# A change to a kernel

A Trainium2 kernel in raw Bass. Each change is traced through the code before it is run; then its result is given, and at the end why.

## The inputs

From the reference program:

~~~python
D_MODEL = 1024
BATCH = 1
SEQ = 512
DEPTH = 1
MIX_WIDTH = D_MODEL
ATT_WIDTH = MIX_WIDTH // 2
ATT_HEAD_DIM = 64
ATT_HEADS = ATT_WIDTH // ATT_HEAD_DIM
ROT_DIM = ATT_HEAD_DIM // 4
ROPE_THETA = 500000.0
MOBA_BLOCK = 256
MOBA_TOPK = 3
Q_CHUNK = 128
MLSTM_WIDTH = MIX_WIDTH - ATT_WIDTH
MLSTM_HEADS = 4
MLSTM_HEAD_DIM = MLSTM_WIDTH // MLSTM_HEADS
MLSTM_CHUNK = 64
CONV_WIDTH = 4
NORM_EPS = 1e-6
IN_SPLITS = (ATT_WIDTH,) * 4 + (MLSTM_WIDTH,) * 5 + (MLSTM_HEADS,) * 2
kernel_name = 'hybrid_moba_mlstm_block'
_drawn_inputs = setup_inputs
def setup_inputs(seed: int = 0) -> dict:
    key = jax.random.key(seed)
    ks = jax.random.split(key, 12)
    f32 = jnp.float32
    nrm = lambda k, shape: jax.random.normal(k, shape, f32)
    in_cols = sum(IN_SPLITS)
    return {
        'x': nrm(ks[0], (BATCH, SEQ, D_MODEL)),
        'pre_norm_g': 1.0 + 0.05 * nrm(ks[1], (DEPTH, D_MODEL)),
        'w_in': nrm(ks[2], (DEPTH, D_MODEL, in_cols)) * D_MODEL ** -0.5,
        'mlstm_i_bias': 0.1 * nrm(ks[3], (DEPTH, MLSTM_HEADS)),
        'mlstm_f_bias': jnp.linspace(3.0, 6.0, MLSTM_HEADS, dtype=f32)[None, :] + 0.01 * nrm(ks[4], (DEPTH, MLSTM_HEADS)),
        'conv_w': nrm(ks[5], (DEPTH, CONV_WIDTH, 2 * MLSTM_WIDTH)) * CONV_WIDTH ** -0.5,
        'conv_b': 0.01 * nrm(ks[6], (DEPTH, 2 * MLSTM_WIDTH)),
        'attn_out_g': 1.0 + 0.05 * nrm(ks[7], (DEPTH, ATT_WIDTH)),
        'mlstm_out_g': 1.0 + 0.05 * nrm(ks[8], (DEPTH, MLSTM_WIDTH)),
        'w_out': nrm(ks[9], (DEPTH, MIX_WIDTH, D_MODEL)) * MIX_WIDTH ** -0.5,
        'post_norm_g': 1.0 + 0.05 * nrm(ks[10], (DEPTH, D_MODEL)),
    }
def setup_inputs(seed=0):
    import zlib
    import numpy as np
    out = dict(_drawn_inputs(seed))
    spreads = {}
    factors = {'mlstm_i_bias': 200.0, 'conv_b': 8.0, 'mlstm_out_g': 12.237, 'attn_out_g': 3.435}
    for name, (base, spread) in spreads.items():
        noise = np.random.default_rng([zlib.crc32(name.encode()), seed]).standard_normal(out[name].shape)
        drawn = base * np.exp(spread * noise) if base else spread * noise
        out[name] = jnp.asarray(drawn.astype(out[name].dtype))
    for name, factor in factors.items():
        out[name] = (out[name] * factor).astype(out[name].dtype)
    return out
~~~

## The kernel

This version passes the check below. Parts that the changes do not touch are left out, as marked.

~~~python
from contextlib import ExitStack
import numpy as np
import concourse.bass as bass
from concourse import mybir
F32 = mybir.dt.float32
F32R = mybir.dt.float32r
ALU = mybir.AluOpType
ACT = mybir.ActivationFunctionType
P = 128
SEQ = 512
D = 1024
NT = SEQ // P
NK = D // P
AW = 512
AH, DH = 8, 64
MH, MD = 4, 128
MV = MD + 2
ROT = DH // 4
# ... lines 19 to 35 left out
S_MV, S_AZ, S_AK, S_AQ, S_AV, S_MZ, S_MO, S_OUT = 0, 12, 24, 36, 48, 56, 64, 72
S_Q = (8, 20, 32, 44)
S_QK = S_Q[0]
# ... lines 39 to 43 left out
X_OF = [c for c, (_k, _n) in enumerate(X_CHUNKS) for _ in range(_n)]
X_BEFORE = {0: 0, 1: 1, 2: 2, 3: 3, 4: 4, 5: 5}
WIDE_UNTIL = 4
FIRST_ON_POOL = S_MO
def by_blocks(n):
    return S_AK <= n < S_AK + NK or S_AQ <= n < S_AQ + NK
def on_pool(n):
# ... lines 51 to 57 stand in the diff
P_AT = [0, 512, 896, 1152]
NU = NT * AH
UNITS = [("mv", t) for t in range(NT)]
for _h, _g in enumerate(("az", "ak", "aq", "av")):
    UNITS += [("qk", 2 * _h), ("qk", 2 * _h + 1)] + [(_g, t) for t in range(NT)]
UNITS += [(_g, t) for _g in ("mz", "mo") for t in range(NT)]
UNIT_SLOT = {("mv", 3): 8, ("az", 3): S_AZ + 8, ("ak", 3): S_AK + 8, ("av", 3): S_AV + 8, ("aq", 3): S_AQ + 8,
             ("mz", 3): S_MZ + 8, ("mo", 3): S_MO + 8}
UNIT_SLOT.update({("qk", n): S_Q[n // 2] + 2 * (n % 2) + 2 for n in range(2 * MH)})
# ... lines 67 to 73 stand in the diff
FOURS_FROM = AH * (NT - 2)
EVENTS = {}
PRIORITY = ("mz", "mz_late", "z", "slot", "z_part", "part", "part_q", "q_out", "ya_half", "ya", "ya_sq", "ya_ms",
            "ya_gate", "y_sq", "y", "y_q_sq", "y_q", "y_fin", "y_end", "cut", "turn")
def _event(step, kind, *what):
    EVENTS.setdefault(step, []).append((kind, what))
for _n in range(2):
    _event(_n, "slot", LAST_SLOT + _n)
    _event(_n, "q_out", 2 + _n)
for _n in range(3):
    _event(_n, "cut", LAST_SLOT + AHEAD + 1 + _n)
for _t in range(NT):
    _event(1 + _t // 2, "mz" if _t >= 2 else "mz_late", _t)
PARTS = {2: 3, 3: 3, 4: 3, 5: 3}
PART_AT = [s for s in range(2, 16) for _ in range(PARTS.get(s, 2))]
OUT_CUTS = {0: 5, 1: 6, 2: 7, 3: 8, 12: 17, 13: 17, 14: 19, 15: 20}
for _n in range(NT):
    for _k in range(NK):
        _at = PART_AT[NK * _n + _k]
        _event(_at, "z_part", _n, _k)
        if _n == NT - 1:
            OUT_CUTS[4 + _k] = _at + 1
    _event(_at + 1, "z", _n)
for _n in sorted(OUT_CUTS):
    _event(OUT_CUTS[_n], "cut", S_OUT + _n)
# ... lines 99 to 102 left out
for _n, _turn in enumerate(TURNS):
# ... lines 104 to 111 left out
OUT_OF = {_out[:2]: _n for _n, _out in enumerate(OUT_ORDER)}
# ... lines 113 to 142 left out
        for kind, what in [e for e in EVENTS.get(s, ()) if e[0] in ("z_part", "part") and e[1][-1] == 0]:
# ... lines 144 to 156 left out
def build(nc, x, pre_g, w_in, i_bias, f_bias, conv_w, conv_b, attn_g, mlstm_g, w_out, post_g, rope, out):
    with ExitStack() as ctx:
        def sb(name, shape, dt=F32):
            return ctx.enter_context(nc.sbuf_tensor(name, shape, dt))
        def sem(name):
            return ctx.enter_context(nc.semaphore(name))
# ... lines 163 to 168 left out
        rarena = sb("rarena", [P, R_SIZE], F32R)
        silu_az = sb("silu_az", [P, NT, AW])
        gy = sb("gy", [P, 2, NT, AW])
        stage = sb("stage", [P, NT, AW])
        rbc = sb("rbc", [P, SEQ])
        gains = sb("gains", [P, AW])
# ... lines 175 to 178 left out
        rope_sb = sb("rope_sb", [P, NT, 2 * ROT])
# ... lines 180 to 188 left out
        rx = sb("rx", [P, NT])
# ... lines 190 to 212 left out
        bank = [ctx.enter_context(nc.psum_tensor(f"bank{i}", [P, 512], F32)) for i in range(8)]
        def f_part(at, *shape):
            n = int(np.prod(shape))
            v = farena[:, at:at + n]
            return v if len(shape) == 1 else v.rearrange("p (a b) -> p a b", a=shape[0]) if len(shape) == 2 \
                else v.rearrange("p (a b c) -> p a b c", a=shape[0], b=shape[1])
# ... lines 219 to 223 left out
        x_sb = f_part(F_X, NT, D)
        decay = [f_part(F_E + P_AT[j], SEQ - P * j) for j in range(NT)]
        upad = f_part(F_U, 2, 516)
        cacc = f_part(F_ACC, 2, SEQ)
        pm = f_part(F_PM, 2, SEQ)
        qk_hi = r_part(R_QK, 2, SEQ)
        qk_lo = r_part(R_QK + 2 * SEQ, 2, SEQ)
        mv = r_part(R_MV, NT * MH, 2 * MV)
        pm_hi = r_part(R_P, 1280)
        pm_lo = r_part(R_P + 1280, 1280)
        gate, ym = gy[:, 0], gy[:, 1]
        rows = [gy[0:16, i // 4, i % 4, :] for i in range(8)]
# ... lines 236 to 243 stand in the diff
        def by_head_order(ap):
            return ap.rearrange("p (h m j) -> p h m j", m=4, h=AH)
        post = stage[:, 0:2].rearrange("p a c -> p (a c)")
        tmp = stage[:, 2:4]
        sm = f_part(F_SM, 2, SEQ)
        prob = f_part(F_P, 2, SEQ)
        ya = f_part(F_YA, 2, AW)
        yb = f_part(F_Y, 2, D)
        quarter = [slice(AW, AW + AW // 2), slice(AW + AW // 2, D)]
        kT_hi = r_part(R_KT, 4, SEQ)
        kT_lo = r_part(R_KT + 4 * SEQ, 4, SEQ)
        v_hl = r_part(R_V, NT * AH, 2 * DH)
# ... lines 256 to 261 left out
        def out_home(n):
            pairs = r_part(R_OUT, 4, SEQ)
# ... lines 264 to 271 left out
            if n in (12, 14):
                at = (3 - n // 14) * AH
                return v_hl[:, at:at + 4], v_hl[:, at + 4:at + 8]
# ... lines 275 to 280 stand in the diff
        par_in = sem("par_in")
        wg_in = sem("wg_in")
        wg_clear = sem("wg_clear")
        rope_in = sem("rope_in")
# ... lines 285 to 296 left out
        ssx_done = sem("ssx_done")
        msx_done = sem("msx_done")
        rx_done = sem("rx_done")
        rbc_ps = sem("rbc_ps")
        rbc_done = sem("rbc_done")
# ... lines 302 to 337 left out
        mpv_ps = sem("mpv_ps")
# ... lines 339 to 348 left out
        az_gained = sem("az_gained")
# ... lines 350 to 354 left out
        turn_lo = sem("turn_lo")
        ym_gated = sem("ym_gated")
# ... lines 357 to 364 stand in the diff
        kt_lo = sem("kt_lo")
        v_hi_done = sem("v_hi_done")
        v_lo_done = sem("v_lo_done")
        qt_hi = sem("qt_hi")
        qt_lo = sem("qt_lo")
# ... lines 370 to 409 left out
        def store(sp, i):
            t = NT - 1 - i
            for c in range(2):
                cols = slice(c * AW, (c + 1) * AW)
                sp.wait_ge(out_ready, 2 * i + c + 1)
                sp.dma_start(out[0, t * P:(t + 1) * P, cols], xr[i][:, cols]).then_inc(out_done[i], 16)
        @block.sync
        def _(sp):
            x2 = x.rearrange("b s d -> (b s) d")
            def load_x(c):
# ... lines 420 to 432 stand in the diff
                    load_x(X_BEFORE[n])
                if n >= RAW:
                    low_done(sp, n - RAW)
# ... lines 436 to 442 left out
                sp.dma_start(dst, src).then_inc(raw_in[n % RAW], 16)
                if n == NK - 1:
                    sp.dma_start(wg_raw[:], w_in[0, :, MG:MG + 8].rearrange("(k p) c -> p k c", p=P)).then_inc(wg_in, 16)
                if n == S_QK + 6:
# ... lines 447 to 457 stand in the diff
            def load_residual(i):
                t = NT - 1 - i
                sp.dma_start(xr[i], x2[t * P:(t + 1) * P, :]).then_inc(xr_in[i], 16)
            sp.wait_ge(ym_gated, NT)
            load_residual(0)
            load_residual(1)
            sp.wait_ge(turn_ps, TURN_OF["ym", NT - 1] + 1)
            load_residual(2)
            load_residual(3)
            store(sp, 0)
            store(sp, 1)
            store(sp, 2)
            sp.wait_ge(out_ready, 2 * NT - 1)
            sp.dma_start(out[0, 0:P, 0:AW], xr[NT - 1][:, 0:AW]).then_inc(out_done[NT - 1], 16)
            sp.wait_ge(out_ready, 2 * NT + 1)
            sp.dma_start(out[0, 0:P, quarter[1]], xr[NT - 1][:, quarter[1]]).then_inc(out_done[NT - 1], 16)
            for i in range(NT):
                sp.wait_ge(out_done[i], 32 + 16 * (i == NT - 1))
        @block.gpsimd
        def _(g):
# ... lines 478 to 487 left out
            for q, bias in enumerate((i_bias, f_bias)):
                row = R_BIAS - R_AG + q
                g.dma_start(prow2[row:row + 1, :].rearrange("o (j h) -> o j h", h=MH),
                            bias.unsqueeze(1).to_broadcast([1, P // MH, MH])).then_inc(par2_in, 16)
# ... lines 492 to 499 left out
            g.affine_select(out=causal[:, SEQ - P:], in_=causal[:, SEQ - P:], compare_op=ALU.is_ge, fill=FAR, base=0,
# ... lines 501 to 504 left out
                            in_=rows[7].rearrange("p (t c) -> p t c", t=NT), compare_op=ALU.is_ge, fill=0.0,
                            base=3, pattern=[[4, NT], [0, P]], channel_multiplier=-1).then_inc(consts, 1)
# ... lines 507 to 517 stand in the diff
            g.wait_ge(msx_done, 1)
            rsqrt(rx[:], msx[:]).then_inc(rx_done, 1)
            g.wait_ge(gmax_done, 1)
# ... lines 521 to 524 left out
            def decay_rows(h):
                if h:
                    g.wait_ge(pm_done, NT * h)
                for j in range(NT):
                    g.dma_start(decay[j], g_dram[4 * j + h:4 * j + h + 1, j * P:].to_broadcast([P, SEQ - j * P]))\
                        .then_inc(g_back, 16)
            def decay_mask(h):
                g.wait_ge(g_back, 16 * NT * (h + 1))
                for j in range(NT):
                    v = decay[j][:, 0:P]
                    g.tensor_tensor(v, v, causalT[:], ALU.add).then_inc(g_masked, 1)
            def head_rsqrt(n):
                g.wait_ge(var_done, n + 1)
                rsqrt(vr[:], vs2[:]).then_inc(vr_done, 1)
# ... lines 539 to 551 left out
            decay_rows(0)
            decay_mask(0)
            for t in range(NT):
# ... lines 555 to 571 stand in the diff
                head_rsqrt(2 * h - 1)
            for b in range(S_MZ + 2, LAST_SLOT + 1):
                cut(b + AHEAD)
                if b == S_MZ + 3:
                    head_rsqrt(2 * MH - 2)
                if b == S_MZ + 5:
                    head_rsqrt(2 * MH - 1)
            def ym_gain(t):
                g.wait_ge(ym_done, 2 * MH)
                g.wait_ge(gain_in, 32)
                g.tensor_tensor(ym[:, t, :], ym[:, t, :], gains[:], ALU.mult).then_inc(ym_gained, 1)
            def ym_gate(n):
# ... lines 584 to 586 left out
                g.tensor_tensor(gate[:, t, :], gate[:, t, :], ym[:, t, :], ALU.mult).then_inc(gate_done, 1)
            def ya_norm(i):
# ... lines 589 to 591 left out
                g.tensor_tensor(yv, yv, rrec[:, AH * i:AH * i + AH].unsqueeze(2).to_broadcast([P, AH, DH]),
                                ALU.mult).then_inc(ya_done, 1)
# ... lines 594 to 611 left out
        def az_evac(a, t):
            projected(a, "az", t)
            a.wait_ge(ssx_done, NT)
            a.activation(silu_az[:, t, :], bank[t][:], ACT.Silu, scale=rx[:, t:t + 1]).then_inc(az_done, 1)
        def mz_evac(a, t):
# ... lines 617 to 619 left out
            a.activation(gate[:, t, :], bank[t][:], ACT.Tanh, scale=rx_half[:, t:t + 1]).then_inc(mz_done, 1)
        def z_evac(a, n):
# ... lines 622 to 627 left out
            a.activation(tmp[:, n % 2, :], shared("z", n)[:], ACT.Tanh, scale=rx_half[:, t:t + 1]).then_inc(z_done, 1)
        @block.scalar
        def _(a):
            def cut(n):
# ... lines 632 to 639 left out
                a.activation(hi, raw, ACT.Copy).then_inc(w_hi_done, 1)
# ... lines 641 to 645 left out
            def x_squares(t):
                if t:
                    a.wait_ge(ssx_done, t)
                for c in range(len(X_CHUNKS)):
                    a.wait_ge(x_in[c], 16)
                a.activation(silu_az[:, 0:2, :].rearrange("p a c -> p (a c)"), x_sb[:, t, :], ACT.Square, accum_out=ssx[:, t:t + 1]).then_inc(ssx_done, 1)
            def mv_high(t):
                projected(a, "mv", t)
                a.wait_ge(rx_done, 1)
                a.activation(mv[:, t * MH:(t + 1) * MH, 0:MD], bank[t][:].rearrange("p (h d) -> p h d", h=MH), ACT.Copy,
                             scale=rx[:, t:t + 1]).then_inc(mv_hi_done, 1)
# ... lines 657 to 673 left out
            a.activation(gate_low_rows, bank[7][P // 2:, :], ACT.Copy).then_inc(gate_split, 1)
# ... lines 675 to 679 left out
            a.activation(rows[1], rows[0], ACT.Exp, scale=-1.0).then_inc(expf_done, 1)
            a.activation(rows[6], gate_rows[0:16, :], ACT.Identity, bias=bcol[:, 0:1]).then_inc(igate_done, 1)
            def decays(h, j):
# ... lines 683 to 691 stand in the diff
                a.wait_ge(silu_done, n + 1)
                if n >= 2:
                    a.wait_ge(st_ps, NT * (n // 2))
                a.activation(qk_hi[:, n % 2, :], cacc[:, n % 2, :], ACT.Copy).then_inc(qk_hi_done, 1)
            def pm_high(h, j):
                n = h * NT + j
                w = SEQ - P * j
                a.wait_ge(pm_done, n + 1)
                if h:
# ... lines 701 to 718 stand in the diff
                k, t = turn_tile(n)
                a.wait_ge(turn_ps, n + 1)
                projected(a, "mo", NT - 1 - t)
                a.activation(xT_hi[:, k:k + 4, t * P:(t + 1) * P], bank[TURN_BANK][:].rearrange("p (k c) -> p k c", k=4),
                             ACT.Copy).then_inc(turn_hi, 1)
            for b in range(S_QK, LAST_SLOT + 1):
                if b == S_QK:
                    cut(b + AHEAD - 2)
                    cut(b + AHEAD - 1)
                if b == S_MZ + 1:
                    for t in range(NT):
                        v_copy(t)
                cut(b + AHEAD)
# ... lines 732 to 739 stand in the diff
                if b == ST_AT[0]:
                    a.wait_ge(aT_done, 1)
                    a.activation(emt[:], bank[7][:, 0:NT * P // 2].rearrange("p (t c) -> p t c", t=NT)[:, :, 32:32 + MH],
                                 ACT.Exp).then_inc(emt_done, 1)
                for h in range(MH):
# ... lines 745 to 751 left out
                            decays(h, 2 * c + 1)
                for c in range(2):
# ... lines 754 to 765 stand in the diff
                if m < 2:
                    a.wait_ge(mpv_ps, MH * NT)
                elif m == 2:
                    a.wait_ge(gate_ps, 1)
                elif m in (3, 15):
                    a.wait_ge(score_ps, AH)
                elif m == 12:
                    a.wait_ge(pv_ps, AH)
                elif m == 13:
                    a.wait_ge(score_ps, 2 * AH)
                elif m == 14:
                    a.wait_ge(pv_ps, 2 * AH)
                else:
                    a.wait_ge(w_used, S_MO + m - 4 + 1)
                a.activation(out_home(m)[0], blocks(w_raw[:, n % RAW, :]), ACT.Copy).then_inc(w_hi_done, 1)
# ... lines 781 to 793 left out
            def pt_high(u):
# ... lines 795 to 798 left out
                a.activation(pT[:, 2 * (u % 2), 0:n], bank[4 + u % 2][:, 0:n], ACT.Copy).then_inc(pt_hi, 1)
            for s in range(STEPS):
# ... lines 801 to 806 left out
                for kind, what in events:
                    if kind == "turn":
                        turn_high(*what)
                    elif kind == "cut" and what[0] < S_OUT:
# ... lines 811 to 815 left out
                for kind, what in events:
                    if kind == "mz_late":
                        mz_evac(a, *what)
                for kind, what in events:
                    i = what[0]
                    if kind == "q_out":
                        q_high(i)
                    elif kind == "ya_sq":
                        a.wait_ge(ya_done, i + 1)
                        junk_free()
                        squares["ya"] += 1
                        a.activation(gains[:], ya[:, i % 2, :], ACT.Square,
                                     accum_out=ssa[:, i:i + 1]).then_inc(ssa_done, 1)
                    elif kind == "y_sq":
# ... lines 830 to 834 left out
                        a.activation(gains[:], shared("y", n)[:], ACT.Square,
                                     accum_out=ssy[:, 2 * i + c:2 * i + c + 1]).then_inc(ssy_done, 1)
                    elif kind == "y_q_sq":
# ... lines 838 to 849 left out
        def _(v):
            links = [0]
            def link(ins):
                links[0] += 1
                ins.then_inc(vchain, 1)
                v.wait_ge(vchain, links[0])
# ... lines 856 to 897 left out
            v.wait_ge(ssx_done, NT)
            v.tensor_scalar(msx[:], ssx[:], 1.0 / D, EPS, ALU.mult, ALU.add).then_inc(msx_done, 1)
            v.wait_ge(rx_done, 1)
            v.tensor_scalar(rx_half[:], rx[:], 0.5, None, ALU.mult).then_inc(rx_half_done, 1)
            v.tensor_scalar(rx_fourth[:], rx[:], 0.25, None, ALU.mult).then_inc(rx_half_done, 1)
# ... lines 903 to 905 left out
            v.tensor_copy(rbc[:], bank[5][:]).then_inc(rbc_done, 1)
            v.wait_ge(rbc_done, 1)
# ... lines 908 to 911 left out
            v.tensor_tensor(gate_rows, gate_rows, rbc[0:P // 2, :], ALU.mult).then_inc(gate_sb, 1)
# ... lines 913 to 934 left out
            def conv_in(n):
                u = upad[:, n % 2, :]
                projected(v, "qk", n)
                v.wait_ge(rbc_done, 1)
                if n >= 2:
                    v.wait_ge(conv_done, n - 1)
                v.tensor_tensor(u[:, KCONV - 1:KCONV - 1 + SEQ], bank[4 + n % 2][:], rbc[:], ALU.mult).then_inc(u_done, 1)
            def conv(n):
# ... lines 943 to 950 left out
                for j in range(1, KCONV):
                    ins = v.scalar_tensor_tensor(out=acc, in0=u[:, j:j + SEQ], scalar=tap[j], in1=acc, op0=ALU.mult,
# ... lines 953 to 961 left out
            def weighted(h, j):
# ... lines 963 to 968 left out
                v.scalar_tensor_tensor(out=pm[:, n % 2, 0:w], in0=bank[6][:, 0:w], scalar=K_SCALE,
                                       in1=decay[j], op0=ALU.mult, op1=ALU.mult).then_inc(pm_done, 1)
            def pm_low(h, j):
# ... lines 972 to 974 left out
                part = (slice(None), slice(P_AT[j], P_AT[j] + w))
                v.tensor_tensor(pm_lo[part], pm[:, n % 2, 0:w], f32(pm_hi[part]), ALU.subtract).then_inc(pm_lo_done, 1)
# ... lines 977 to 983 left out
            def head_stats(n):
# ... lines 985 to 999 left out
                link(v.tensor_tensor(vs1[:], vs1[:], iden[:], ALU.mult))
                v.tensor_scalar(vs2[:], vs1[:], EPS, None, ALU.add).then_inc(var_done, 1)
                v.wait_ge(rx_half_done, 2)
                link(v.tensor_tensor(iden[:], iden[:], rx_fourth[:, t0:t0 + 2], ALU.mult))
            def head_norm(n):
# ... lines 1005 to 1007 left out
                link(v.tensor_tensor(hsc[:], vr[:], iden[:], ALU.mult))
                for q in range(2):
                    ins = v.tensor_scalar(ym[:, t0 + q, h * MD:(h + 1) * MD], pv[:, q, 0:MD], mva[:, q, 0:1],
                                          hsc[:, q:q + 1], ALU.subtract, ALU.mult)
# ... lines 1012 to 1029 stand in the diff
                v.wait_ge(kt_hi, m + 1)
                v.tensor_tensor(kT_lo[:, m, :], whole[:, m, :], f32(kT_hi[:, m, :]), ALU.subtract).then_inc(kt_lo, 1)
            def v_low(t):
                part = v_hl[:, t * AH:(t + 1) * AH]
                v.wait_ge(v_hi_done, t + 1)
                v.tensor_tensor(part[:, :, DH:], stage[:, t, :].rearrange("p (h d) -> p h d", h=AH),
                                f32(part[:, :, 0:DH]), ALU.subtract).then_inc(v_lo_done, 1)
            def q_low(m):
                v.wait_ge(qt_hi, m + 1)
                v.tensor_tensor(q_lo[:, m, :], whole[:, m, :], f32(q_hi[:, m, :]), ALU.subtract).then_inc(qt_lo, 1)
            for b in range(S_QK, LAST_SLOT + 1):
                if b == S_QK:
                    cut(b + AHEAD - 2)
                    cut(b + AHEAD - 1)
                if b - 2 in PE_ST:
                    weighted(*PE_ST[b - 2])
                for h in range(MH):
# ... lines 1047 to 1054 stand in the diff
                    head_norm(2 * PE_PV[b - 3][0] + PE_PV[b - 3][1] // 2)
                if b - 2 in PE_PV:
                    head_sum(*PE_PV[b - 2])
                cut(b + AHEAD)
                if b == S_QK:
                    gate_low()
                if b == S_QK + 1:
                    gate_sums()
                if b == S_QK + 2:
                    gate_maxima()
                if b == S_QK + 6:
# ... lines 1066 to 1068 left out
                for c in range(2):
                    for m in (2 * c, 2 * c + 1):
                        if b == S_AQ - 3 + (m > 0):
# ... lines 1072 to 1078 stand in the diff
                if b - 2 in PE_PV and PE_PV[b - 2][1] % 2 == 1:
                    head_stats(2 * PE_PV[b - 2][0] + PE_PV[b - 2][1] // 2)
                for h in range(MH):
# ... lines 1082 to 1085 left out
            def turn(n):
                k, t = turn_tile(n)
                part = (slice(None), slice(k, k + 4), slice(t * P, (t + 1) * P))
                v.wait_ge(turn_hi, n + 1)
                v.tensor_tensor(xT_lo[part], bank[TURN_BANK][:].rearrange("p (k c) -> p k c", k=4), f32(xT_hi[part]),
                                ALU.subtract).then_inc(turn_lo, 1)
            def mz_gate(t):
                v.wait_ge(mz_done, t + 1)
                v.scalar_tensor_tensor(out=gate[:, t, :], in0=gate[:, t, :], scalar=1.0, in1=bank[t][:], op0=ALU.add,
                                       op1=ALU.mult).then_inc(mz_gated, 1)
            def z_gate(n):
# ... lines 1097 to 1099 left out
                v.scalar_tensor_tensor(out=ym[:, t, :], in0=tmp[:, n % 2, :], scalar=1.0, in1=gate[:, t, :], op0=ALU.add,
                                       op1=ALU.mult).then_inc(ym_gated, 1)
            def ya_half(i, q):
                if i < NT - 1:
                    v.wait_ge(yt_ps, AH * i + 4 * q + 4)
                else:
                    v.wait_ge(pv_ps, AH * i + 4 * q + 4)
# ... lines 1107 to 1131 left out
            def ya_whole(i):
                if i == NT - 1:
                    v.wait_ge(prob_done, NU)
                    v.reciprocal(rrec[:, AH * i:AH * i + AH], rsum[:, AH * i:AH * i + AH]).then_inc(rrec_done, 1)
                ya_half(i, 1)
                if i < NT - 1:
                    v.reciprocal(rrec[:, AH * i:AH * i + AH], rsum[:, AH * i:AH * i + AH]).then_inc(rrec_done, 1)
# ... lines 1139 to 1143 left out
                v.tensor_tensor(yv, yv, rrec[:, AH * i:AH * i + AH].unsqueeze(2).to_broadcast([P, AH, DH]),
                                ALU.mult).then_inc(ya_done, 1)
            def ya_scale(i):
                v.wait_ge(ssa_done, i + 1)
                v.tensor_scalar(msa[:, i:i + 1], ssa[:, i:i + 1], 1.0 / AW, EPS, ALU.mult, ALU.add).then_inc(msa_done, 1)
            def ya_gate(i):
# ... lines 1150 to 1152 left out
                v.wait_ge(az_gained, NT)
                v.scalar_tensor_tensor(out=silu_az[:, t, :], in0=ya[:, i % 2, :], scalar=ra[:, i:i + 1],
                                       in1=silu_az[:, t, :], op0=ALU.mult, op1=ALU.mult).then_inc(ya_gated, 1)
            def y_gain(i, c):
# ... lines 1157 to 1161 left out
                v.tensor_tensor(yb[:, i % 2, cols], shared("y", n)[:], post[:, cols], ALU.mult).then_inc(y_done, 1)
            def y_quarter(q):
# ... lines 1164 to 1169 left out
                v.tensor_tensor(yb[:, i % 2, cols], bank[(5, 7)[q]][:, 0:AW // 2], post[:, cols],
                                ALU.mult).then_inc(yq_done, 1)
# ... lines 1172 to 1176 left out
            def y_mean(i):
                if i == NT - 1:
                    v.wait_ge(ssq_done, 2)
                    v.scalar_tensor_tensor(out=msy[:, i:i + 1], in0=ssq[:, 1:2], scalar=1.0 / D, in1=msy[:, i:i + 1],
                                           op0=ALU.mult, op1=ALU.add).then_inc(msy_done, 1)
# ... lines 1182 to 1186 left out
            def y_out(i, c):
# ... lines 1188 to 1193 left out
                for cols in quarter if (i, c) == (NT - 1, 1) else (cols,):
                    v.scalar_tensor_tensor(out=xr[i][:, cols], in0=yb[:, i % 2, cols], scalar=ry[:, i:i + 1],
                                           in1=xr[i][:, cols], op0=ALU.mult, op1=ALU.add).then_inc(out_ready, 1)
            for s in range(STEPS):
# ... lines 1198 to 1205 left out
                for kind, what in events:
                    if kind == "mz":
                        mz_gate(*what)
                    elif kind == "z":
                        z_gate(*what)
                if LAG_T <= s < NU + LAG_T:
                    pt_low(s - LAG_T)
                for kind, what in events:
                    if kind == "mz_late":
                        mz_gate(*what)
                for kind, what in events:
                    if kind == "q_out":
                        q_low(*what)
                    elif kind == "ya_half":
                        ya_half(*what, 0)
                    elif kind == "ya":
                        ya_whole(*what)
                    elif kind == "ya_ms":
                        ya_scale(*what)
                    elif kind == "ya_gate":
                        ya_gate(*what)
                    elif kind == "y":
                        y_gain(*what)
                    elif kind == "y_q":
                        y_quarter(*what)
                    elif kind == "y_fin" and what[0] < NT - 1:
                        y_mean(*what)
                    elif kind == "y_end":
                        y_out(*what)
        @block.tensor
        def _(pe):
# ... lines 1237 to 1304 left out
            def rx_rows():
                pe.wait_ge(rx_done, 1)
                pe.wait_ge(xt_lo, NK)
                for t in range(NT):
                    mm = pe.transpose(bank[5][:, t * P:(t + 1) * P], rx[:, t:t + 1].to_broadcast([P, P]), ident[:])
# ... lines 1310 to 1316 stand in the diff
                    mm = pe.transpose(bank[6][:, t * P:(t + 1) * P], rope_cols[q][:, t * P:(t + 1) * P], ident[:])
                mm.then_inc(rope_ps, 1)
# ... lines 1319 to 1325 left out
            def head_scores(h, j):
# ... lines 1327 to 1330 left out
                else:
                    pe.wait_ge(rope_rows_done, 2)
# ... lines 1333 to 1337 left out
            def head_values(h, t):
# ... lines 1339 to 1347 left out
                for j in range(t + 1):
                    w = slice(P_AT[j] + (t - j) * P, P_AT[j] + (t - j + 1) * P)
                    pe.matmul(o[:, 0:2 * MV], pm_hi[:, w], mv[:, j * MH + h, :], start=j == 0, stop=False)
                    mm = pe.matmul(o[:, 0:MV], pm_lo[:, w], mv[:, j * MH + h, 0:MV], start=False, stop=j == t)
# ... lines 1352 to 1358 left out
            keep_busy(3)
            for k in range(NK - 1):
# ... lines 1361 to 1367 stand in the diff
                if first:
                    if n == 0:
                        pe.wait_ge(xt_lo, NK)
                    elif n == 1:
                        pe.wait_ge(rbc_done, 1)
# ... lines 1373 to 1389 left out
            def mz_slot(b):
                by_slot(b, b - S_MZ, NK, x_part, lambda t: pe.wait_ge(v_raw, t + 1))
            for b in range(S_QK, LAST_SLOT):
                if b < S_MZ and (b - S_QK) % 12 < 4:
                    n = 2 * ((b - S_QK) // 12) + (b - S_QK) % 12 // 2
                    qk_slot(b, n, b % 2 == 0)
                elif b < S_AK:
                    by_slot(b, b - S_AZ, NK, x_part, lambda t: pe.wait_ge(mv_lo_done, t + 1))
                elif b < S_AQ:
                    by_block(b, b - S_AK, lambda m: pe.wait_ge(az_done, m + 1))
                elif b < S_AV:
                    by_block(b, b - S_AQ, lambda m: pe.wait_ge(kq_ready, m + 1))
                elif b < S_MZ:
# ... lines 1403 to 1409 stand in the diff
                mlstm(b)
            def shared_free(kind, n):
                before, m = SHARED[kind, n][1]
                pe.wait_ge({"mz": mz_gated, "z": z_done, "y": y_done, "pt": pt_lo}[before], m + 1)
            def z_part(n, k):
                t, slot = NT - 1 - n, S_MO + k
                if n == 0:
                    low_done(pe, slot)
                if k == 0:
                    shared_free("z", n)
                mm = product(shared("z", n)[:], *x_part(k, t), *w_part(slot), k == 0, k == NK - 1)
# ... lines 1421 to 1433 left out
            def turned(i, k):
                pe.wait_ge(turn_lo, TURN_OF["ym" if k < 4 else "ya", i] + 1)
            def out_part(i, c, k):
                n, slot = OUT_OF[i, c], S_OUT + NK * c + k
# ... lines 1438 to 1445 left out
            def out_quarter(q, k):
                slot = S_OUT + NK + k
# ... lines 1448 to 1458 left out
            def pair_scores(s):
                t, h = unit(s)
                n = (t + 1) * P
                pe.wait_ge(qt_lo, h // 2 + 1 if s < AH else 4)
                pe.wait_ge(kt_lo, 4)
                if s < 2:
                    pe.wait_ge(num_done, MH * NT)
# ... lines 1466 to 1504 left out
            for s in range(STEPS):
# ... lines 1506 to 1515 left out
                if 0 <= u < NU:
# ... lines 1517 to 1520 left out
                    else:
                        pe.wait_ge(u_done, 2 * MH)
# ... lines 1523 to 1564 left out
~~~

## The check

Each version is built for the chip and then run in the instruction-level simulator with its race detector on. The run must end, and the outputs must be finite and agree with the reference within bounds. A version can fail by a data race, a semaphore race, a deadlock, NaN or inf, wrong values, a read of memory that it has not written, or a refusal by the build. The simulator fills memory that was never written with NaN and refuses most reads of bytes that still belong to an earlier tile.

## Change 1, to the kernel above

~~~diff
--- before.py
+++ after.py
@@ -51,7 +51,7 @@
     return n >= FIRST_ON_POOL
 R_PRE, R_AG, R_MG, R_CB, R_CW, R_BIAS, R_END = 0, 8, 12, 16, 24, 56, 58
 F_X = 0
-F_E, F_PM, F_ACC, F_COS, F_U, F_END = 0, 1280, 2304, 3328, 4096, 5128
+F_E, F_PM, F_ACC, F_COS, F_SIN, F_U, F_END = 0, 1280, 2304, 3328, 3840, 4352, 5384
 F_SM, F_P, F_YA, F_Y = 0, 1024, 2048, 3072
 R_MV, R_QK, R_P, R_KT, R_V, R_SIZE = 0, 4160, 6208, 8768, 12864, 16960
 R_PT, R_OUT, R_QT = 0, 2048, 4608
@@ -67,7 +67,7 @@
 ST_AT = [S_Q[h] + (10, 8, 8, 8)[h] for h in range(MH)]
 PE_ST = {ST_AT[h] + j: (h, j) for h in range(MH) for j in range(NT)}
 PE_PV = {ST_AT[h] + NT + t: (h, t) for h in range(MH) for t in range(NT)}
-MOVES, MOVES_AT = 5, (S_AQ + 8, S_AV + 8)
+OUT_AT, BACK_AT = (S_AQ + 6, S_AV + 6), (S_AQ + 8, S_AV + 8)
 LAST_SLOT = S_MO - 2
 LAG_T, LAG_PV, LAG_FOLD, LAG_YT = 2, 3, 5, 6
 N_WIDE = AH * (NT - 1)
@@ -236,8 +236,7 @@
         gate_rows, gate_low_rows = (stage[0:P // 2, i, :] for i in range(2))
         bcol = pcol[0:16, R_BIAS:R_END]
         by_dims, whole = stage, gate
-        cos_t, sin_t = f_part(F_COS, SEQ), gains[:]
-        rope_raw = [stage[:, 3 - q, :] for q in range(2)]
+        rope_t = [f_part(F_COS, SEQ), f_part(F_SIN, SEQ)]
         rope_cols = [silu_az[:, 3 - q, :] for q in range(2)]
         def by_block_order(ap):
             return ap.rearrange("p (m h j) -> p h m j", m=4, h=AH)
@@ -275,6 +274,7 @@
             if n == 15:
                 return kT_hi[:, :, (NT - 1) * P:], kT_lo[:, :, (NT - 1) * P:]
             return blocks(w_hi[:, n - 4]), blocks(w_lo[:, n - 4])
+        kq_dram = nc.dram_tensor("kq_rows", (2, AH, DH, SEQ), F32, kind="Internal").ap()
         g_dram = nc.dram_tensor("g_rows", (16, SEQ), F32, kind="Internal").ap()
         x_in = [sem(f"x_in{c}") for c in range(len(X_CHUNKS))]
         idle_set = sem("idle_set")
@@ -357,8 +357,8 @@
         rope_cols_done = sem("rope_cols_done")
         rope_ps = sem("rope_ps")
         rope_rows_done = sem("rope_rows_done")
-        tables_done = sem("tables_done")
         kq_ready = sem("kq_ready")
+        kq_out = [sem(f"kq_out{w}") for w in range(2)]
         kq_moved = [sem(f"kq_moved{w}") for w in range(2)]
         v_raw = sem("v_raw")
         kt_hi = sem("kt_hi")
@@ -420,13 +420,14 @@
                 k, n = X_CHUNKS[c]
                 cols = slice(k * P, (k + n) * P)
                 sp.dma_start(x_sb[:, :, cols], x2[:, cols].rearrange("(t p) d -> p t d", p=P)).then_inc(x_in[c], 16)
-            def move(w, n):
-                m, h = n // AH, n % AH
+            def rows_out(w, m):
+                sp.wait_ge(kq_ready, NT * w + m + 1)
+                sp.dma_start(kq_dram[w, :, ROT * m:ROT * m + ROT, :], by_dims[:, m, :]).then_inc(kq_out[w], 16)
+            def rows_back(w, m):
+                sp.wait_ge(kq_out[w], 16 * NT)
                 if w:
                     sp.wait_ge(kt_lo, NT)
-                sp.wait_ge(kq_ready, NT * w + m + 1)
-                to = DH * (h % 2) + ROT * m
-                sp.dma_start(whole[to:to + ROT, h // 2, :], by_dims[ROT * h:ROT * h + ROT, m, :])\
+                sp.dma_start(whole[:, m, :], kq_dram[w, 2 * m:2 * m + 2].rearrange("h d s -> (h d) s"))\
                     .then_inc(kq_moved[w], 16)
             for n, (mat, kind, k, c) in enumerate(SLOTS):
                 if n in X_BEFORE:
@@ -447,11 +448,15 @@
                     sp.wait_ge(ssx_done, NT)
                     sp.dma_start(gains[:], attn_g.to_broadcast([P, AW])).then_inc(gain_in, 16)
                 for w in range(2):
-                    for i in range(MOVES * (n - MOVES_AT[w]), min(MOVES * (n - MOVES_AT[w] + 1), 4 * AH)):
-                        if n >= MOVES_AT[w]:
-                            move(w, i)
-                if n == S_MO:
-                    sp.wait_ge(kq_ready, 2 * NT)
+                    for c in range(2):
+                        if n == OUT_AT[w] + c:
+                            rows_out(w, 2 * c)
+                            rows_out(w, 2 * c + 1)
+                        if n == BACK_AT[w] + c:
+                            rows_back(w, 2 * c)
+                            rows_back(w, 2 * c + 1)
+                if n == S_AQ + 4:
+                    sp.wait_ge(az_gained, NT)
                     sp.dma_start(gains[:], mlstm_g.to_broadcast([P, AW])).then_inc(gain_in, 16)
             sp.wait_ge(v_lo_done, NT)
             sp.dma_start(post, post_g.to_broadcast([P, D])).then_inc(post_in, 16)
@@ -507,11 +512,6 @@
             g.memset(mv[:, :, MD:MV].bitcast(F32), 1.0).then_inc(mv_ones, 1)
             g.memset(mv[:, :, MV + MD:].bitcast(F32), 0.0).then_inc(mv_ones, 1)
             g.dma_start(rope_sb[:], rope.rearrange("(t p) c -> p t c", p=P)).then_inc(rope_in, 16)
-            g.wait_ge(rope_in, 16)
-            for q in range(2):
-                g.tensor_copy(rope_cols[q].rearrange("p (t h j) -> p t h j", t=NT, h=AH),
-                              rope_sb[:, :, ROT * q:ROT * q + ROT].unsqueeze(2).to_broadcast([P, NT, AH, ROT]))\
-                    .then_inc(rope_cols_done, 1)
             def rsqrt(dst, src):
                 return g.tensor_tensor(dst, src, mhalf[:, 0:src.shape[1]], ALU.pow)
             g.wait_ge(consts, 1)
@@ -555,17 +555,7 @@
                 g.wait_ge(az_done, t + 1)
                 g.wait_ge(gain_in, 16)
                 g.tensor_tensor(silu_az[:, t, :], silu_az[:, t, :], gains[:], ALU.mult).then_inc(az_gained, 1)
-            def tables():
-                g.wait_ge(rope_rows_done, 2)
-                g.wait_ge(rbc_done, 1)
-                g.tensor_tensor(cos_t, rope_raw[0], rbc[:], ALU.mult).then_inc(tables_done, 1)
-                g.tensor_tensor(sin_t, rope_raw[1], rbc[:], ALU.mult).then_inc(tables_done, 1)
-            decay_rows(1)
-            head_rsqrt(0)
-            decay_mask(1)
-            head_rsqrt(1)
-            tables()
-            for h in range(2, MH):
+            for h in range(1, MH):
                 decay_rows(h)
                 head_rsqrt(2 * h - 2)
                 decay_mask(h)
@@ -683,9 +673,17 @@
                 a.wait_ge(g_masked, NT * h + j + 1)
                 a.activation(decay[j], decay[j], ACT.Exp, bias=aT[:, j, 4 * j + h:4 * j + h + 1])\
                     .then_inc(decay_done, 1)
+            def rope_spread(q):
+                a.wait_ge(rope_in, 16)
+                a.wait_ge(rx_done, 1)
+                a.wait_ge(ssx_done, NT)
+                for t in range(NT):
+                    a.activation(rope_cols[q][:, t * P:(t + 1) * P].rearrange("p (h j) -> p h j", h=AH),
+                                 rope_sb[:, t, ROT * q:ROT * q + ROT].unsqueeze(1).to_broadcast([P, AH, ROT]),
+                                 ACT.Copy, scale=rx[:, t:t + 1]).then_inc(rope_cols_done, 1)
             def rope_part(q):
                 a.wait_ge(rope_ps, q + 1)
-                a.activation(rope_raw[q], bank[6][:], ACT.Copy).then_inc(rope_rows_done, 1)
+                a.activation(rope_t[q], bank[6][:], ACT.Copy).then_inc(rope_rows_done, 1)
             def conv_silu(n):
                 a.wait_ge(conv_done, n + 1)
                 a.activation(cacc[:, n % 2, :], cacc[:, n % 2, :], ACT.Silu).then_inc(silu_done, 1)
@@ -701,18 +699,18 @@
                     a.wait_ge(mpv_ps, NT * h)
                 a.activation(pm_hi[:, P_AT[j]:P_AT[j] + w], pm[:, n % 2, 0:w], ACT.Copy).then_inc(pm_hi_done, 1)
             def k_high(m):
-                a.wait_ge(kq_moved[0], 16 * AH * 4)
+                a.wait_ge(kq_moved[0], 16 * NT)
                 a.activation(kT_hi[:, m, :], whole[:, m, :], ACT.Copy).then_inc(kt_hi, 1)
             def v_copy(t):
                 projected(a, "av", t)
-                a.wait_ge(kq_moved[1], 16 * AH * 4)
+                a.wait_ge(kq_out[1], 16 * NT)
                 a.activation(stage[:, t, :], bank[t][:], ACT.Copy, scale=rx[:, t:t + 1]).then_inc(v_raw, 1)
             def v_high(t):
                 a.wait_ge(v_raw, t + 1)
                 a.activation(v_hl[:, t * AH:(t + 1) * AH, 0:DH], stage[:, t, :].rearrange("p (h d) -> p h d", h=AH),
                              ACT.Copy).then_inc(v_hi_done, 1)
             def q_high(m):
-                a.wait_ge(kq_moved[1], 16 * AH * 4)
+                a.wait_ge(kq_moved[1], 16 * NT)
                 a.wait_ge(mpv_ps, MH * NT)
                 a.activation(q_hi[:, m, :], whole[:, m, :], ACT.Copy).then_inc(qt_hi, 1)
             def turn_high(n):
@@ -732,8 +730,11 @@
                 if b == S_QK:
                     a.wait_ge(onep_done, 1)
                     a.activation(rows[0], rows[2], ACT.Ln).then_inc(ln_done, 1)
-                if b in (S_QK + 2, S_QK + 6):
-                    rope_part((b - S_QK - 2) // 4)
+                for q in range(2):
+                    if b == S_QK + 1 + 2 * q:
+                        rope_spread(q)
+                    if b == S_QK + 4 + 3 * q:
+                        rope_part(q)
                 if b == S_QK + 3:
                     a.wait_ge(gmax_done, 1)
                     a.activation(gate_rows[32:48, :], rows[2], ACT.Copy, scale=-1.0).then_inc(gneg_done, 1)
@@ -754,12 +755,13 @@
                     for t in (2 * c, 2 * c + 1):
                         if b == S_AK - 3 + c:
                             az_evac(a, t)
-                        if b == S_MZ + 2 + c:
+                        if b == S_MZ + 1 + c:
                             v_high(t)
                 if S_AQ + 5 <= b < S_AQ + 5 + NT:
                     k_high(b - S_AQ - 5)
-                if S_MZ + 5 <= b:
-                    q_high(b - S_MZ - 5)
+                if S_MZ + 5 <= b < S_MZ + 7:
+                    q_high(2 * (b - S_MZ - 5))
+                    q_high(2 * (b - S_MZ - 5) + 1)
             def out_cut(n):
                 m = n - S_OUT
                 a.wait_ge(raw_in[n % RAW], 16 * (n // RAW + 1))
@@ -1012,18 +1014,18 @@
                 ins.then_inc(ym_done, 1)
             def kq_rows(w, m):
                 projected(v, ("ak", "aq")[w], m)
-                v.wait_ge(tables_done, 2)
+                v.wait_ge(rope_rows_done, 2)
                 if w and m == 0:
-                    v.wait_ge(kq_moved[0], 16 * AH * 4)
+                    v.wait_ge(kq_out[0], 16 * NT)
                 if m:
                     v.tensor_tensor(by_dims[:, m, :], bank[m][:], rbc[:], ALU.mult).then_inc(kq_ready, 1)
                     return
                 if w:
                     v.wait_ge(kq_ready, NT)
                 turned = by_dims[:, NT - 1, :]
-                v.tensor_tensor(by_dims[:, 0, :], bank[0][:], cos_t, ALU.mult)
+                v.tensor_tensor(by_dims[:, 0, :], bank[0][:], rope_t[0], ALU.mult)
                 link(v.stream_shuffle(turned, bank[0][:], [i // ROT * ROT + (i + HALF) % ROT for i in range(32)]))
-                link(v.tensor_tensor(turned, turned, sin_t, ALU.mult))
+                link(v.tensor_tensor(turned, turned, rope_t[1], ALU.mult))
                 v.tensor_tensor(by_dims[:, 0, :], by_dims[:, 0, :], turned, ALU.add).then_inc(kq_ready, 1)
                 v.wait_ge(kq_ready, NT * w + 1)
             def k_low(m):
@@ -1047,8 +1049,9 @@
                     for c in range(2):
                         if b == S_Q[h] + 2 * c + 6:
                             qk_low(2 * h + c)
-                if S_MZ + 5 <= b:
-                    q_low(b - S_MZ - 5)
+                if S_MZ + 5 <= b < S_MZ + 7:
+                    q_low(2 * (b - S_MZ - 5))
+                    q_low(2 * (b - S_MZ - 5) + 1)
                 if b - 3 in PE_ST:
                     pm_low(*PE_ST[b - 3])
                 if b - 3 in PE_PV and PE_PV[b - 3][1] % 2 == 1:
@@ -1072,7 +1075,7 @@
                             kq_rows(0, m)
                         if b == S_AV - 3 + (m > 0):
                             kq_rows(1, m)
-                        if b == S_MZ + 3 + c:
+                        if b == S_MZ + 2 + c:
                             v_low(m)
                 if S_AQ + 6 <= b < S_AQ + 6 + NT:
                     k_low(b - S_AQ - 6)
@@ -1310,7 +1313,7 @@
                 mm.then_inc(rbc_ps, 1)
             def rope_rows(q):
                 pe.wait_ge(par_done, 2)
-                pe.wait_ge(rope_cols_done, q + 1)
+                pe.wait_ge(rope_cols_done, NT * q + NT)
                 if q:
                     pe.wait_ge(rope_rows_done, q)
                 for t in range(NT):
@@ -1361,7 +1364,6 @@
                 mv_slot(k)
             gate_rows_of()
             rx_rows()
-            rope_rows(0)
             mv_slot(NK - 1)
             def qk_slot(b, n, first):
                 low_done(pe, b)
@@ -1403,7 +1405,9 @@
                     by_slot(b, b - S_AV, NK, x_part, lambda t: pe.wait_ge(kq_ready, NT + t + 1))
                 else:
                     mz_slot(b)
-                if b == S_QK + 4:
+                if b == S_QK + 3:
+                    rope_rows(0)
+                if b == S_QK + 6:
                     rope_rows(1)
                 if b == S_QK + 5:
                     gate_cols()
~~~

### Trace

1. Hunks in order.
- Offsets: `F_SIN` 3840 is new; `F_U` 4096→4352 and `F_END` 5128→5384.
- `MOVES` becomes `OUT_AT` (42, 54) and `BACK_AT` (44, 56).
- `rope_t` in `farena` replaces `cos_t`, `sin_t` (in `gains`) and `rope_raw` (in `stage`).
- `kq_dram` (2, 8, 64, 512) is added.
- Semaphore `tables_done` goes, `kq_out[2]` comes.
- SP: `rows_out` and `rows_back` replace `move`. The `mlstm_g` load moves from n=64 to n=40, behind `az_gained`.
- Pool: the rope copies and `tables` go; the head loop starts at 1.
- ACT: `rope_spread` is added, `rope_part` moves, and waits of 512 become 64.
- ACT: `v_high` is one slot earlier; `q_high` runs twice per slot.
- DVE: `kq_rows` waits change; `q_low` runs twice per slot; `v_low` is one slot earlier.
- PE: `rope_rows` is called at b=11 and b=14, with `rope_cols_done` thresholds 4 and 8.

2. Space in `farena`. cos is 3328..3840, sin 3840..4352, `upad` 4352..5384 (2·516 = 1032). The growth is 256 floats, 1 KiB per partition. Does sin overwrite live `x_sb` (0..4096)? `rope_part` waits `rope_ps`, which comes after `rx_rows` with `pe.wait_ge(xt_lo, NK)` in PE order, and the ACT squares of x are behind `ssx_done`. `yb` (3072..5120) is written by DVE after its own reads of `rope_t`. No conflict.

3. Rope values. The old product was transpose(rope)·`rbc`. The new one scales token rows by `rx[:, t:t+1]` before the transpose. Column t*128 + h*16 + j holds `rope_sb[:, t, 16q+j]` in both forms, so the values agree. A `[P,1]` scale with `ACT.Copy` is legal; ScalarE accepts pointer scale operands. `silu_az[:, 2:4]` is outside the square junk in `0:2`.

4. Rope schedule. ACT spreads q=0 at b=9 (`rope_cols_done` 4) and q=1 at b=11 (8). PE transposes at b=11 and b=14, the second waiting `rope_rows_done` 1. ACT evacuates at b=12 and b=15. Can ACT at b=12 and PE wait on each other? PE needs only ACT work from b≤11 for its first transpose, so no. `az_evac` rewrites `silu_az` at b=21 and 22, after ACT has waited `rope_ps` 2. Bank 6 is next written in `head_scores`, with `pe.wait_ge(rope_rows_done, 2)` printed there.

5. Waits that went with `tables`. `kq_rows(0,0)` writes `stage[:,0]`, where `gate_rows` lives, at b=33. DVE has by then passed `weighted` (b=20 to 23), whose decay input depends on the DRAM gate rows and on ACT's wait for `aT_done`. The full waits of `weighted` are left out, so this link is only partly visible, but nothing printed contradicts it. The Pool loop with h=1 emits rows(1), rsqrt(0), mask(1), rsqrt(1), the same sequence as before.

6. The gains. At n=40 SP waits `az_gained` 4. The second increment of `gain_in` therefore follows every Pool wait of 16, and `ym_gain` asks for 32. `az_evac` runs at b=21 and 22, so SP is not blocked by slots it has yet to load.

7. The bounce through DRAM. `rows_out(w,m)` maps partition 16h+j to `kq_dram[w,h,16m+j,:]`. `rows_back(w,m)` reads heads 2m and 2m+1, so partition 64(h%2)+d of `whole[:, m, :]` receives them, which is what `move` gave. The shapes are [8,16,512] against [128,512], with equal element counts. The Trainium skill describes DMAs whose two sides have their dims split differently, so this is probably accepted. The read waits `kq_out[w]` ≥ 64, all four full counts, as the Trainium skill's DMA page requires for a DMA reading what another wrote.

8. Deadlock in the bounce. The events cut `LAST_SLOT + AHEAD + 1 + _n` for three slots and `S_OUT` is 72, so 62+AHEAD+3 = 71 and AHEAD = 6. SP at n=42 needs `kq_rows(0,1)` at b=34, which needs cuts to 40. SP at n=54 needs b=46, which needs cuts to 52. Both are loaded. `kq_rows(1,0)` at b=45 waits `kq_out[0]` 64, issued at n=42 and 43. `v_copy` at b=57 waits `kq_out[1]` 64, issued at n=54 and 55. No cycle appears.

9. V. At b=57 `v_copy` for all t precedes `v_high(0)` and `v_high(1)`. `v_low(0)` at b=58 waits `v_hi_done` 1. These close.

10. Q. `LAST_SLOT` = `S_MO - 2` = 62 and `S_MZ + 5` = 61. The old loop ran q_high(0) at b=61 and q_high(1) at b=62. The printed `_event(_n, "q_out", 2 + _n)` then ran m=2 at step 0 and m=3 at step 1. The new loop runs m=0,1 at b=61 and m=2,3 at b=62. Was the event removed? No hunk touches the event lines, nor `if kind == "q_out": q_high(i)` and `if kind == "q_out": q_low(*what)`. Tiles 2 and 3 are therefore produced twice, and `qt_hi` and `qt_lo` each reach 6.

11. Is the repeat ordered? ACT at b=62 writes `q_hi[:,2]` (`qt_hi` 3) and `q_hi[:,3]` (4). DVE at b=62 reads `q_hi[:,2]` after `v.wait_ge(qt_hi, m + 1)` = 3. At step 0 ACT writes `q_hi[:,2]` again; the waits of `q_high` are `kq_moved[1]` 64 and `mpv_ps` 16, and neither covers DVE's read in `q_low(2)`. The second `q_low(2)` waits `qt_hi` ≥ 3, already met by the first write, so its read can overlap the second write.

12. PE as third party. `pair_scores` for s=4,5 waits `qt_lo` 3 and for s=6,7 waits `qt_lo` 4. Both counts are complete after the b=62 pass. The repeat for m=3 at step 1 writes `q_hi[:,3]` and `q_lo[:,3]` with no wait on any PE read of them, and those PE reads do not wait for counts 5 or 6. Some step lines are left out, but the printed helper waits provide no edge, and an unseen wait would have to cover both rewrites and their second consumers. The rewritten values are identical, so wrong numbers are unlikely; the accesses of ACT and DVE are still unordered.

13. Does it hang or become a semaphore race first? The extra increments only raise counts above thresholds of at most 4, and each semaphore has one incrementing engine in queue order. Neither follows.

14. Weighing. The rope scaling, the DRAM bounce and the gains reload all close on printed waits. The remaining build risk is the shape split of `rows_out`. The duplicated `q_out` work leaves ACT's second write to `q_hi` unordered with DVE's second reads. The expected first failure is a data race reported around steps 0 and 1.

Verdict before the run: it fails with a data race (chance of passing: 6 in 100).

### Result

The version failed with a data race.

~~~text
RaceCondition: Single-core race (core 0)
WRITE(rarena) without proper synchronization with prior op READ(rarena) which is DVE instruction #336, but this WRITE is only synchronized with DVE instructions through #335.
Prior Instruction I-2086 : DVE TensorTensor wait:S[qt_hi]>=3 out=[dt.float32r@rarena_set+7680:[[16960, 128], [1, 512]]] in=[dt.float32@gy_set+1024:[[4096, 128], [1, 512]], dt.float32@rarena_set+5632:[[16960, 128], [1, 512]]] op=AluOpType.subtract  update:S[qt_lo]++1
Current Instruction I-976 : ACT Activation wait:S[mpv_ps]>=16 out=[dt.float32r@rarena_set+5632:[[16960, 128], [1, 512]]] in=[dt.float32@gy_set+1024:[[4096, 128], [1, 512]], 0, 1, 0] func=ActivationFunctionType.Copy  update:S[qt_hi]++1
~~~

## Trying a fix

Steps 10 and 11 found it: I-976 is ACT's repeated `q_high(2)`, writing `rarena` 5632 while DVE I-2086, `q_low(2)` with `qt_hi` >= 3, reads it. Each tile must be produced once, so the old `q_out` event goes; the doubled b=61 and b=62 calls stay.

~~~diff
--- before.py
+++ after.py
@@ -80,5 +80,4 @@
 for _n in range(2):
     _event(_n, "slot", LAST_SLOT + _n)
-    _event(_n, "q_out", 2 + _n)
 for _n in range(3):
     _event(_n, "cut", LAST_SLOT + AHEAD + 1 + _n)
~~~

Tiles 0 to 3 are now split once each at b=61 and b=62, so `qt_hi` and `qt_lo` end at 4, which meets every printed threshold. No second write meets the reads of DVE or PE. The remaining risk is a fault later than step 0 that the race hid, likely in a left-out wait on `gate`, `gains` or the shifted `upad`. The printed waits show none, so a pass is expected. Chance of passing: 88 in 100.

The patched version passed the check.

The run confirms that the duplicate was the fault and that nothing behind it fails this check; the patched version was not run on a chip. The patch cures the race and gives up no part of the change. "Each tile must be produced once" is too strong: an ordered repeat would also be safe. The `q_out` branches of ACT and DVE and the `PRIORITY` entry are now dead and could go. The forecast's "left-out wait" was a guess.

## Why change 1 failed

The deciding rule is the check's: a compute engine's write must be synchronized with every prior read of the same bytes by another engine. Before the change the slots made m = 0, 1 and the events made m = 2, 3, so each tile was written once, before its only `q_low`.

Harm on a chip is unclear. The repeat should store equal values, but a late `q_low(3)` could read `whole[:, 3]`, an alias of `gate[:, 3]`, around `mz_evac(3)`, whose waits are left out.

The trace in hindsight. The forecast was right. Steps 10 and 11 held and decided the case: they found the duplicate, the two accesses and the missing order.

Step 12's "The rewritten values are identical, so wrong numbers are unlikely" was a guess for `q_low(3)`, since the waits of `mz_evac` are left out. Its ordering with PE and step 5's `weighted` link also rested on left-out lines.

The patched version keeps the DRAM bounce, the rope scaling and the gains reload, which settles the doubts about the shape split and deadlock for the check. The rewrites of step 12 are absent from it.

To carry over. When work moves from an event table into an unrolled loop, list every index each caller issues and look for one issued twice. A repeated write must be ordered after the first pass's readers, by a wait of its own or by one that already covers them, and the readers of the second pass must be ordered after it. Cumulative thresholds met by the first pass do not order the second.
